# A change to a kernel

A Trainium2 kernel in raw Bass. Each change is traced through the code before it is run; then its result is given, and at the end why.

## The inputs

From the reference program:

~~~python
D_MODEL = 1024
BATCH = 1
SEQ = 256
DEPTH = 2
DEC_BATCH = 8
DEC_SEQ = 1
PAST_LEN = 2048
PAGE_SIZE = 128
D_CONV = D_MODEL // 2
CONV_W = 3
RET_HEADS = 4
RET_DK = 128
RET_DV = 128
D_RET = RET_HEADS * RET_DK
RET_CHUNK = 128
ROPE_BASE = 10000.0
D_FF = 3584
N_EXPERTS = 8
TOP_K = 2
D_EXPERT = 3584
D_PLE = 256
EPS = 1e-6
N_IN = 3 * D_CONV + 4 * D_RET + 2 * D_MODEL
N_DENSE = (DEPTH + 1) // 2
N_MOE = DEPTH // 2
kernel_name = "hybrid_conv_retention_moe_decoder_step"
_drawn_inputs = setup_inputs
def setup_inputs(seed: int = 0) -> dict:
    key = jax.random.key(seed)
    ks = jax.random.split(key, 32)
    f32 = jnp.float32
    nrm = lambda k, shape, scale: jax.random.normal(k, shape, f32) * scale
    gain = lambda k, shape: 1.0 + 0.02 * jax.random.normal(k, shape, f32)
    return {
        "x_prompt": nrm(ks[0], (BATCH, SEQ, D_MODEL), 1.0),
        "x_sample": nrm(ks[1], (DEC_BATCH, DEC_SEQ, D_MODEL), 1.0),
        "state_conv": nrm(ks[2], (DEPTH, DEC_BATCH, CONV_W - 1, D_CONV), 1.0),
        "state_ret": nrm(ks[3], (DEPTH, DEC_BATCH, RET_HEADS, RET_DK, RET_DV), 0.1),
        "p_prompt": nrm(ks[4], (DEPTH, BATCH, SEQ, D_PLE), 1.0),
        "p_sample": nrm(ks[5], (DEPTH, DEC_BATCH, DEC_SEQ, D_PLE), 1.0),
        "norm_mix_g": gain(ks[6], (DEPTH, D_MODEL)),
        "w_in": nrm(ks[7], (DEPTH, D_MODEL, N_IN), D_MODEL ** -0.5),
        "conv_w": nrm(ks[8], (DEPTH, CONV_W, D_CONV), CONV_W ** -0.5),
        "w_conv_out": nrm(ks[9], (DEPTH, D_CONV, D_MODEL), D_CONV ** -0.5),
        "w_ret_out": nrm(ks[10], (DEPTH, RET_HEADS * RET_DV, D_MODEL), (RET_HEADS * RET_DV) ** -0.5),
        "w_o": nrm(ks[11], (DEPTH, D_MODEL, D_MODEL), D_MODEL ** -0.5),
        "norm_ffn_g": gain(ks[12], (DEPTH, D_MODEL)),
        "w_dense_gu": nrm(ks[13], (N_DENSE, D_MODEL, 2 * D_FF), D_MODEL ** -0.5),
        "w_dense_down": nrm(ks[14], (N_DENSE, D_FF, D_MODEL), D_FF ** -0.5),
        "w_router": nrm(ks[15], (N_MOE, D_MODEL, N_EXPERTS), D_MODEL ** -0.5),
        "w_exp_gu": nrm(ks[16], (N_MOE, N_EXPERTS, D_MODEL, 2 * D_EXPERT), D_MODEL ** -0.5),
        "w_exp_down": nrm(ks[17], (N_MOE, N_EXPERTS, D_EXPERT, D_MODEL), D_EXPERT ** -0.5),
        "norm_ple_g": gain(ks[18], (DEPTH, D_MODEL)),
        "w_ple": nrm(ks[19], (DEPTH, D_PLE, D_MODEL), D_PLE ** -0.5),
        "w_ple_gate": nrm(ks[20], (DEPTH, D_MODEL, D_MODEL), D_MODEL ** -0.5),
        "norm_final_g": gain(ks[21], (D_MODEL,)),
    }
def setup_inputs(seed=0):
    import zlib
    import numpy as np
    out = dict(_drawn_inputs(seed))
    spreads = {}
    factors = {'norm_ple_g': 5.186, 'norm_final_g': 2.73}
    for name, (base, spread) in spreads.items():
        noise = np.random.default_rng([zlib.crc32(name.encode()), seed]).standard_normal(out[name].shape)
        drawn = base * np.exp(spread * noise) if base else spread * noise
        out[name] = __import__('jax').numpy.asarray(drawn.astype(out[name].dtype))
    for name, factor in factors.items():
        out[name] = (out[name] * factor).astype(out[name].dtype)
    return out
~~~

## The kernel

This version passes the check below. Parts that the changes do not touch are left out, as marked.

~~~python
import math
import numpy as np
import concourse.bass as bass
from concourse import mybir
from contextlib import ExitStack
D = 1024
SEQ = 256
NB = 8
T = SEQ + NB
KT = D // 128
DC = 512
NH = 4
# ... lines 13 to 15 left out
NE = 8
# ... lines 17 to 22 left out
TT = 88
CH = 2048
RAW, CAST = 6, 3
AHEAD = 2
RING = 3
C_ID, C_ONE, C_CENT = 0, 128, 256
# ... lines 29 to 34 left out
NCONST = C_TRI + TT
# ... lines 36 to 80 left out
ITEMS = 3 * NE
# ... lines 82 to 93 left out
TB = tile_bases()
NORM_OF = {("in", 0): 0, ("ffn", 0): 1, ("ple", 0): 2, ("in", 1): 3, ("ffn", 1): 4, ("ple", 1): 5}
GAIN = {0: 0, 3: 8, 1: 16, 4: 24, 2: 32, 5: 40, 6: 48}
CONVW = 56
def program(nc, A, O):
# ... lines 99 to 102 left out
    with es:
# ... lines 104 to 114 left out
        con = sb("con", [128, NCONST])
# ... lines 116 to 123 left out
        rstd = sb("rstd", [128, T])
# ... lines 125 to 131 left out
        PS = es.enter_context(nc.psum_tensor("PS", [128, 8, 512], F32))
# ... lines 133 to 143 left out
        zt = z[:, :].rearrange("p (t c) -> p t c", c=T)
# ... lines 145 to 172 left out
        yh, yl = xh[:, D:2 * D], xl[:, D:2 * D]
        sel = ph[0:TT, 0:2, :].rearrange("p a t -> p (a t)")[:, 0:384].rearrange("p (i s) -> p i s", i=3)
        selT = pl[:, 0, :]
# ... lines 176 to 191 left out
        tile_ready, tile_taken = sem("tile_ready"), sem("tile_taken")
# ... lines 193 to 195 left out
        pool_chain, dve_chain = sem("pool_chain"), sem("dve_chain")
# ... lines 197 to 217 left out
        psig = sem("psig")
        wr_hi, wr_lo = sem("wr_hi"), sem("wr_lo")
        tok_ready, tokh_done, tokl_done = sem("tok_ready"), sem("tokh_done"), sem("tokl_done")
        logit_ready, route_act, route_dve, rank_ready, routed = (
            sem("logit_ready"), sem("route_act"), sem("route_dve"), sem("rank_ready"), sem("routed"))
# ... lines 223 to 230 left out
        scat_ready, scat_taken, moe_done = sem("scat_ready"), sem("scat_taken"), sem("moe_done")
# ... lines 232 to 234 left out
        sq2_ready, lgT_ready, lgT_done, count_ready = (sem("sq2_ready"), sem("lgT_ready"),
                                                       sem("lgT_done"), sem("count_ready"))
# ... lines 237 to 283 left out
        def _(sp):
# ... lines 285 to 290 left out
            sp.dma_start(con[:, 0:256], A["constants"][:, 0:256]).then_inc(in_id, 16)
# ... lines 292 to 298 left out
            for l in range(DEPTH):
                b = CB[l]
                win = rows(A["w_in"][l], 8)
                if l == 0:
                    for i in range(14):
                        load(b["in"] + i, win[:, :, 256 * i:256 * i + 256])
                        if i == 1:
                            sp.dma_start(con[:, 256:], A["constants"][:, 256:]).then_inc(in_con, 16)
# ... lines 307 to 358 left out
        def _(pool):
            n_chain = [0]
            def link(ins):
                n_chain[0] += 1
                ins.then_inc(pool_chain, 1)
                pool.wait_ge(pool_chain, n_chain[0])
            def squares(norm):
                tiles = {0: 5, 5: 5, 6: 6}.get(norm, KT)
# ... lines 367 to 390 left out
            for l in range(DEPTH):
# ... lines 392 to 405 left out
                pool.wait_ge(tile_taken, t["in"] + 12)
# ... lines 407 to 440 left out
                for j in range(KT):
                    pool.wait_ge(tile_taken, t["ret"] + j + 1)
                    pool.tensor_tensor(zt[:, j, :], zt[:, j, :], zt[:, 16 + j, :], ALU.add).then_inc(m32, 1)
# ... lines 444 to 453 left out
        def dense_act(act, cast, root, split_x):
            b, t = CB[0], TB[0]
            def pair(q, c, tile, turns=0):
                gb = ffn_tiles(q)[0]
                cast(c + AHEAD, turns)
                act.wait_ge(tile_taken, tile + 2 + 12 * turns)
                nc.scalar.activation(gb, gb, ACT.Silu).then_inc(f_silu, 1)
                cast(c + 1 + AHEAD, turns)
# ... lines 462 to 465 left out
            for hf in range(2):
                c0 = b["ffn"] + 22 * hf
                t0 = t[f"gu{hf}"]
                if hf == 0:
                    cast(c0 + AHEAD)
                    root(1)
                    act.wait_ge(tile_taken, t0 + 2)
                    nc.scalar.activation(ffn_tiles(0)[0], ffn_tiles(0)[0], ACT.Silu).then_inc(f_silu, 1)
                    cast(c0 + 1 + AHEAD)
                else:
                    pair(7, c0, t0)
                with act.Fori(0, 2) as it:
                    for q in range(3):
                        pair(7 * hf + 1 + q, c0 + 2 + 2 * q, t0 + 4 + 4 * q, it)
                        hi(7 * hf + q, q, it)
# ... lines 481 to 492 stand in the diff
                if i == 0:
                    root(norm)
                if last and i == 1:
# ... lines 496 to 505 stand in the diff
        def after(eng, sem_, n):
            if not (isinstance(n, int) and n <= 0):
                eng.wait_ge(sem_, n)
        def moe_act(act, cast, root, split_x):
            b = CB[1]["ffn"]
# ... lines 511 to 536 left out
            def full(c, turns, m):
                for s in range(6):
                    cast(c + s + AHEAD, turns)
# ... lines 540 to 543 left out
            def item(it, before):
                t0 = it * MOE_TURNS
                if before is not None:
                    act.wait_ge(y_ready, before + 1)
                    for i in range(2):
                        nc.scalar.activation(yh[:, 512 * i:512 * i + 512], PS[:, i, :], ACT.Copy,
                                             scale=sgate[:, 0:1]).then_inc(yh_done, 1)
                for s in range(4):
                    cast(b + s + AHEAD, t0)
# ... lines 553 to 562 left out
                for s in range(2):
                    cast(b + 40 + s + AHEAD, t0)
            act.wait_ge(routed, 1)
            n = act.value_load(passes[0:1, 0:1], min_val=1, max_val=3)
            last = act.value_load(passes[0:1, 1:2], min_val=NE - 1, max_val=ITEMS - 1)
# ... lines 568 to 570 left out
            with act.Fori(0, last) as before:
                item(before + 1, before)
            act.wait_ge(y_ready, last + 1)
            for i in range(2):
                nc.scalar.activation(yh[:, 512 * i:512 * i + 512], PS[:, i, :], ACT.Copy,
                                     scale=sgate[:, 0:1]).then_inc(yh_done, 1)
            split_x(5)
            ple_act(act, cast, root, split_x, 1, n * (NE * MOE_TURNS))
        def slot_chunk(b, s):
            return (b["conv"] if s < 2 else b["gate"] - 2) + s
        def gate_tile(n):
            return zt[:, 8 + n % 4, :] if n < 8 else zt[:, 8 + n, :]
        @block.scalar
        def _(act):
            def cast(c, turns=0):
                act.wait_ge(raw_landed[c % RAW], 16 * (c // RAW + 1) + 16 * turns)
                if not (isinstance(turns, int) and c + RAW * turns < CAST):
                    act.wait_ge(chunk_begun, RAW * turns + c - CAST + 2)
                nc.scalar.activation(whi[:, c % CAST, :], raw[:, c % RAW, :], ACT.Copy).then_inc(hi_done, 1)
            def split_x(norm, tiles=range(KT)):
                for j in tiles:
                    act.wait_ge(*x_at(norm, j))
                    nc.scalar.activation(xht[:, j, :], x[:, j, :], ACT.Copy,
                                         scale=vec[:, GAIN[norm] + j:GAIN[norm] + j + 1]).then_inc(xh_ready, 1)
# ... lines 595 to 610 left out
            act.wait_ge(tile_taken, 1)
            split_x(0, range(0, 1))
            cast(0)
            split_x(0, range(1, 8))
            cast(1)
            for l in range(DEPTH):
                b, t = CB[l], TB[l]
                mixn = NORM_OF["in", l]
                cast(b["in"] + AHEAD)
                root(mixn)
                for i in range(1, 14):
                    cast(b["in"] + i + AHEAD)
# ... lines 623 to 632 left out
                def sigmoids(s):
                    for n in (2 * s - 4, 2 * s - 3):
                        act.wait_ge(tile_taken, t["gate"] + n + 1)
                        g = gate_tile(n)
                        nc.scalar.activation(g, g, ACT.Sigmoid).then_inc(gsig, 1)
                for s in range(SLOTS):
# ... lines 639 to 659 left out
                    cast(slot_chunk(b, s) + AHEAD)
                    if s > 2:
                        sigmoids(s - 1)
# ... lines 663 to 667 left out
                sigmoids(9)
# ... lines 669 to 672 left out
                def m_round(j):
                    act.wait_ge(m32, 8 * l + j + 1)
                    nc.scalar.activation(frt[:, 8 + j, :], zt[:, j, :], ACT.Copy).then_inc(m_hi, 1)
                def take_pw(j):
                    p = t["pw"] + j
                    act.wait_ge(tile_ready, p + 1)
                    nc.scalar.activation(zt[:, 20 + j, :], PS[:, p % RING, 0:T], ACT.Copy).then_inc(tile_taken, 1)
                for i in range(2):
                    cast(b["ret"] + i + AHEAD)
                    for j in range(4 * i, 4 * i + 4 - i):
                        m_round(j)
                act.wait_ge(tile_taken, t["pw"])
                take_pw(0)
                m_round(7)
                take_pw(1)
                take_pw(2)
                cast(b["pw"] + AHEAD)
                for j in range(3, KT):
# ... lines 691 to 697 stand in the diff
                else:
                    moe_act(act, cast, root, split_x)
            act.wait_ge(stat_ready, 6)
            nc.scalar.activation(frs[:, 0, :], PS[0:TT, 1, 0:3], ACT.Sqrt, bias=epsb[0:TT, :],
# ... lines 702 to 707 left out
        def dense_dve(dve, v, cast, recip, take, split_x):
            b, t = CB[0], TB[0]
            def pair(q, c, p, turns=0, first=False, pos=None):
                gb, ub_, ab = ffn_tiles(q)
                cast(c + AHEAD, turns)
                if first:
                    recip(1)
                for s in range(2):
                    take(p + s, gb[:, s, :], rstd[:, :], turns12=12 * turns)
                if pos is not None:
                    product(q - 1, p - 4, turns)
                cast(c + 1 + AHEAD, turns)
                if pos is not None:
                    rest(q - 1, pos, turns)
                for s in range(2):
                    take(p + 2 + s, ub_[:, s, :], rstd[:, :], turns12=12 * turns)
            def product(q, p, turns=0):
                gb, ub_, ab = ffn_tiles(q)
                dve.wait_ge(f_silu, q + 1 + 3 * turns)
                dve.wait_ge(tile_taken, p + 4 + 12 * turns)
# ... lines 728 to 734 left out
            for hf in range(2):
                c0, t0 = b["ffn"] + 22 * hf, t[f"gu{hf}"]
                pair(7 * hf, c0, t0, first=(hf == 0))
                with dve.Fori(0, 2) as it:
                    for q in range(3):
                        pair(7 * hf + 1 + q, c0 + 2 + 2 * q, t0 + 4 + 4 * q, it, pos=q)
                product(7 * hf + 6, t0 + 24)
# ... lines 742 to 772 stand in the diff
        def moe_dve(dve, v, cast, recip, take, split_x, link, n_chain, newton, more_squares):
            b = CB[1]["ffn"]
            recip_cols = rt[:, 0:3]
            dve.wait_ge(wr_hi, 1)
            v.tensor_tensor(wrl[:, :], wrr[:, :], wrh[:, :].bitcast(F32), ALU.subtract).then_inc(wr_lo, 1)
# ... lines 778 to 782 left out
            link(v.tensor_scalar(rt[:, 232:235], PS[0:TT, 7, 24:27], 1.0 / D, EPS, ALU.mult, ALU.add))
            link(v.reciprocal(rg[:, :, 0], recip_cols))
# ... lines 785 to 793 left out
            mask = rt[:, 150:174].rearrange("p (t e) -> p t e", t=3)
            gm = rt[:, 174:222].rearrange("p (i t e) -> p i t e", i=2, t=3)
            cnt = rt[0:1, 222:232]
            link(v.tensor_tensor(lg, PS[0:TT, 7, 0:24].rearrange("p (t e) -> p t e", t=3),
# ... lines 798 to 808 left out
            link(v.tensor_copy(idf[:, :, :], idx[:, :, :]))
# ... lines 810 to 821 left out
            v.tensor_tensor(mask, eq[:, 0], eq[:, 1], ALU.add).then_inc(route_dve, 1)
# ... lines 823 to 826 left out
            link(v.tensor_scalar(posm[:, :, 0:NE], PS[0:TT, 7, 32:56].rearrange("p (t e) -> p t e", t=3),
                                 10000.0, None, ALU.add))
            link(v.tensor_tensor(posm[:, :, 0:NE], posm[:, :, 0:NE], mask, ALU.mult))
            link(v.tensor_scalar(posm[:, :, 0:NE], posm[:, :, 0:NE], -10000.0, None, ALU.add))
# ... lines 831 to 836 left out
            link(v.tensor_tensor(den, ex[:, :, 0], ex[:, :, 1], ALU.add))
            link(v.reciprocal(rden, den))
            link(v.tensor_tensor(gt, ex, rden.unsqueeze(2).to_broadcast([TT, 3, 2]), ALU.mult))
            for i in range(2):
                link(v.tensor_tensor(gm[:, i], eq[:, i], gt[:, :, i:i + 1].to_broadcast([TT, 3, 8]), ALU.mult))
            for ps in range(3):
                v.tensor_tensor(rg[:, :, 2 + NE * ps:2 + NE * ps + NE], gm[:, 0], gm[:, 1], ALU.add).then_inc(dve_chain, 1)
            n_chain[0] += 3
            dve.wait_ge(count_ready, 1)
            link(v.max(cnt[:, 0:8], PS[0:1, 7, 64:72]))
            link(v.tensor_scalar(cnt[:, 8:9], cnt[:, 0:1], 128.5, 1.0, ALU.is_gt, ALU.add))
            link(v.scalar_tensor_tensor(cnt[:, 9:10], cnt[:, 0:1], 256.5, cnt[:, 8:9], ALU.is_gt, ALU.add))
            v.tensor_scalar(passes[:, 1:2], cnt[:, 9:10], float(NE), -1.0, ALU.mult, ALU.add).then_inc(dve_chain, 1)
            v.tensor_copy(passes[:, 0:1], cnt[:, 9:10]).then_inc(dve_chain, 1)
            for ps in range(1, 3):
                v.tensor_scalar(posm[:, :, NE * ps:NE * ps + NE], posm[:, :, 0:NE], -128.0 * ps, None,
                                ALU.add).then_inc(dve_chain, 1)
            v.tensor_scalar(posm[:, :, ITEMS:ITEMS + 1], posm[:, :, 0:1], -384.0, None, ALU.add).then_inc(dve_chain, 1)
# ... lines 855 to 863 left out
                    v.tensor_tensor(gl[:, 512 * i:512 * i + 512], PS[:, 5 + i, :],
                                    gh[:, 512 * i:512 * i + 512].bitcast(F32), ALU.subtract).then_inc(gl_done, 1)
            def outputs(it):
                for i in range(2):
                    dve.wait_ge(yh_done, it * 2 + i + 1)
# ... lines 869 to 878 stand in the diff
                v.scalar_tensor_tensor(aam, PS[:, 3, :], srs[:, 0:1], sgm, ALU.mult, ALU.mult).then_inc(aa_done, 1)
            def lo(m):
                dve.wait_ge(aTh_done, m + 1)
                v.tensor_tensor(actT_l, PS[:, 4, :], actT_h.bitcast(F32), ALU.subtract).then_inc(aTl_done, 1)
            def full(c, turns, m):
                for s in range(6):
                    if s == 2:
                        lo(m - 1)
                    cast(c + s + AHEAD, turns)
                    if s == 4:
                        product(m)
            def item(it, before):
                t0 = it * MOE_TURNS
                back = (lambda tiles: scattered(before, tiles)) if before is not None else (lambda tiles: None)
                if before is not None:
                    outputs(before)
                cast(b + AHEAD, t0)
                cast(b + 1 + AHEAD, t0)
# ... lines 897 to 900 left out
                cast(b + 2 + AHEAD, t0)
                back((2, 3))
                cast(b + 3 + AHEAD, t0)
# ... lines 904 to 906 left out
                cast(b + 4 + AHEAD, t0)
                back((6, 7))
                dve.wait_ge(selT_ready, it + 1)
                v.tensor_copy(selT, PS[:, 7, 128:128 + T]).then_inc(selT_done, 1)
                select(slice(1, 2) if before is None else it + 1)
                cast(b + 5 + AHEAD, t0)
                lo(it * 7)
                for s in range(2, 6):
                    cast(b + 4 + s + AHEAD, t0)
# ... lines 916 to 922 left out
                for s in range(2):
                    cast(b + 40 + s + AHEAD, t0)
            dve.wait_ge(routed, 1)
            n = dve.value_load(passes[0:1, 0:1], min_val=1, max_val=3)
            last = dve.value_load(passes[0:1, 1:2], min_val=NE - 1, max_val=ITEMS - 1)
            gathered(0)
            turned(0)
            item(0, None)
# ... lines 931 to 937 stand in the diff
                split_x(40, 5, j)
                if j == 4:
                    more_squares()
            ple_dve(dve, v, cast, recip, take, split_x, 1, n * (NE * MOE_TURNS))
        @block.vector
        def _(dve):
            v = nc.vector
            n_chain = [0]
            def link(ins):
                n_chain[0] += 1
                ins.then_inc(dve_chain, 1)
                dve.wait_ge(dve_chain, n_chain[0])
            def cast(c, turns=0):
                dve.wait_ge(hi_done, RAW * turns + c + 1)
                v.tensor_tensor(wlo[:, c % CAST, :], raw[:, c % RAW, :],
                                whi[:, c % CAST, :].bitcast(F32), ALU.subtract).then_inc(lo_done, 1)
            def split_x(n8, norm, j):
                dve.wait_ge(xh_ready, n8 + j + 1)
                v.scalar_tensor_tensor(xlt[:, j, :], x[:, j, :], vec[:, GAIN[norm] + j:GAIN[norm] + j + 1],
                                       xht[:, j, :].bitcast(F32), ALU.mult, ALU.subtract).then_inc(xl_ready, 1)
            def newton(y, ms, last=None):
                link(v.tensor_tensor(ms, ms, y, ALU.mult))
                link(v.scalar_tensor_tensor(ms, ms, -0.5, y, ALU.mult, ALU.mult))
                if last is None:
                    link(v.scalar_tensor_tensor(y, ms, 1.5, y, ALU.add, ALU.mult))
                else:
                    v.scalar_tensor_tensor(y, ms, 1.5, y, ALU.add, ALU.mult).then_inc(last, 1)
            def more_squares():
                v.tensor_tensor(nwt[:, :], x[:, 5, :], x[:, 5, :], ALU.mult).then_inc(dve_chain, 1)
                n_chain[0] += 1
                for j in (6, 7):
                    link(v.tensor_tensor(sq_root[:, :], x[:, j, :], x[:, j, :], ALU.mult))
                    ins = v.tensor_tensor(nwt[:, :], nwt[:, :], sq_root[:, :], ALU.add)
                    if j == 6:
                        link(ins)
                ins.then_inc(sq2_ready, 1)
            def recip(norm):
                k = turn_of(norm)
                dve.wait_ge(root_ready, k + 1)
                v.tensor_scalar(nwt[:, :], PS[:, 3, 0:T], 1.0 / D, EPS, ALU.mult, ALU.add).then_inc(ms_ready, 1)
                link(v.reciprocal(rstd[:, :], sq_root[:, :]))
                dve.wait_ge(ms_ready, k + 1)
                newton(rstd[:, :], nwt[:, :], rstd_ready)
                dve.wait_ge(rstd_ready, k + 1)
            def take(p, dst, in1, op=ALU.mult, turns12=0):
                dve.wait_ge(tile_ready, p + 1 + turns12)
                v.tensor_tensor(dst, PS[:, p % RING, 0:T], in1, op).then_inc(tile_taken, 1)
            v.memset(epsb[:, :], EPS).then_inc(eps_done, 1)
            dve.wait_ge(tile_ready, 1)
            v.tensor_copy(vec[:, 0:56], PS[:, 0, 0:56]).then_inc(tile_taken, 1)
            for j in range(KT):
                dve.wait_ge(tile_ready, 2 + j)
                v.tensor_copy(x[:, j, :], PS[:, (1 + j) % RING, 0:T]).then_inc(tile_taken, 1)
                dve.wait_ge(tile_taken, 2 + j)
            cast(0)
            for j in range(KT):
                split_x(0, 0, j)
# ... lines 995 to 998 left out
            v.tensor_copy(cst[:, :, :, :].rearrange("p l k c -> p (l k c)"), PS[:, 9 % RING, 0:128]).then_inc(tile_taken, 1)
            cast(1)
            dve.wait_ge(in_con, 16)
            for l in range(DEPTH):
                b, t = CB[l], TB[l]
                mixn = NORM_OF["in", l]
                def w_in(i):
                    cast(b["in"] + i + AHEAD)
                    if i == 0:
                        recip(mixn)
                    for s in range(2):
                        take(t["in"] + 2 * i + s, zt[:, 2 * i + s, :], rstd[:, :])
# ... lines 1011 to 1013 left out
                def rope(X, half, n):
                    def tab(a, lo):
                        return a[lo:lo + 64, :].unsqueeze(1).to_broadcast([64, 4, T])
                    if half == 0:
                        v.tensor_tensor(rtmp[0:64], X[64:128], tab(sin, 64), ALU.mult).then_inc(dve_chain, 1)
                        n_chain[0] += 1
                        link(v.tensor_tensor(rtmp[64:128], X[0:64], tab(sin, 0), ALU.mult))
                    else:
                        link(v.tensor_tensor(X, X, cos.unsqueeze(1).to_broadcast([128, 4, T]), ALU.mult))
                        v.tensor_tensor(X, X, rtmp, ALU.add).then_inc(rope_ready, 1)
                        dve.wait_ge(rope_ready, n)
                old = cst[:, l, :, :].rearrange("p k (b w) -> p k b w", w=2)
                def conv(tap):
                    for j in range(4):
# ... lines 1028 to 1032 left out
                        else:
                            v.scalar_tensor_tensor(yp, ub[:, j, tap:tap + SEQ], w, yp, ALU.mult, ALU.add).then_inc(dve_chain, 1)
# ... lines 1035 to 1053 left out
                def gated(s):
                    for n in (2 * s - 4, 2 * s - 3):
                        dve.wait_ge(gsig, 16 * l + n + 1)
                        v.tensor_tensor(zt[:, n, :], zt[:, n, :], gate_tile(n), ALU.mult).then_inc(a_gated, 1)
                for s in range(SLOTS):
                    if 1 <= s < NH + 1:
                        r = 4 * l + s - 1
                        def state(hf):
                            dve.wait_ge(kv_outer, 2 * r + hf + 1)
                            S = St[r % 2][:, 512 * hf:512 * hf + 512]
                            v.scalar_tensor_tensor(S, S, float(np.float32(GAMMA[s - 1])), PS[:, 7, :],
                                                   ALU.mult, ALU.add).then_inc(s_new, 1)
# ... lines 1066 to 1077 left out
                    if s == 7:
                        dve.wait_ge(groot_ready, l + 1)
                        link(v.reciprocal(gstat[:, 1, :], gstat[:, 0, :]))
                        link(v.tensor_scalar(gstat[:, 0, :], PS[0:TT, 3, 0:12], 1.0 / DK, EPS, ALU.mult, ALU.add))
# ... lines 1082 to 1088 left out
                    cast(slot_chunk(b, s) + AHEAD)
# ... lines 1090 to 1098 left out
                    if s < 2:
                        for j in range(4 * s, 4 * s + 4):
                            p = t["conv"] + j
                            dve.wait_ge(tile_ready, p + 1)
                            v.tensor_copy(zt[:, j, :], PS[:, p % RING, 0:T]).then_inc(tile_taken, 1)
                    else:
                        for n in (2 * s - 4, 2 * s - 3):
                            take(t["gate"] + n, gate_tile(n), rstd[:, :])
                def m_rest(j):
                    dve.wait_ge(m_hi, 8 * l + j + 1)
                    v.tensor_tensor(frt[:, 16 + j, :], zt[:, j, :], frt[:, 8 + j, :].bitcast(F32),
                                    ALU.subtract).then_inc(m_lo, 1)
                dve.wait_ge(a_gated, 8 * (l + 1))
                for i in range(2):
                    for j in range(4 * i, 4 * i + 4):
                        if j % 4 == 2:
                            cast(b["ret"] + i + AHEAD)
                        p = t["ret"] + j
                        rg_ = zt[:, 16 + j, :]
                        dve.wait_ge(gsig, 16 * l + 8 + j + 1)
                        dve.wait_ge(tile_ready, p + 1)
                        v.tensor_tensor(rg_, PS[:, p % RING, 0:T], rg_, ALU.mult).then_inc(tile_taken, 1)
                        if j >= 2:
                            m_rest(j - 2)
                m_rest(6)
                m_rest(7)
                cast(b["pw"] + AHEAD)
                dve.wait_ge(tile_taken, t["o"])
# ... lines 1127 to 1139 stand in the diff
                else:
                    moe_dve(dve, v, cast, recip, take, split_x, link, n_chain, newton, more_squares)
            v.tensor_tensor(nwt[:, :], x[:, 6, :], x[:, 6, :], ALU.mult).then_inc(sq2_ready, 1)
            v.tensor_tensor(sq_root[:, :], x[:, 7, :], x[:, 7, :], ALU.mult).then_inc(sq2_ready, 1)
            dve.wait_ge(root_ready, 6)
            link(v.tensor_scalar(frs[:, 2, :], PS[0:TT, 1, 0:3], 1.0 / D, EPS, ALU.mult, ALU.add))
            link(v.reciprocal(frs[:, 1, :], frs[:, 0, :]))
# ... lines 1147 to 1152 left out
        def x_split(n8):
            return xl_ready, [n8 + k + 1 for k in range(KT)]
        def pw_pe(chunk, l):
            b, t = CB[l], TB[l]
            chunk(b["pw"], t["pw"], 2, 8, ph[:, 2 * l:2 * l + 2, :], pl[:, 2 * l:2 * l + 2, :])
        def ple_pe(pe, chunk, stat, l, turns=0):
            b, t = CB[l], TB[l]
            for i in range(4):
                chunk(b["pg"] + i, t["pg"] + 2 * i, 8, 2, xht, xlt, turns=turns,
# ... lines 1162 to 1165 left out
        def moe_pe(pe, ready, three, chunk, stat):
            mm = nc.tensor.matmul
            b = CB[1]["ffn"]
            pe.wait_ge(wr_lo, 1)
            pe.wait_ge(idr_done, 1)
            for k in range(KT):
                pe.wait_ge(xl_ready, 32 + k + 1)
                ins = three(PS[0:NE, 7, 0:T], wrh[:, 8 * k:8 * k + 8], wrl[:, 8 * k:8 * k + 8],
                            xht[:, k, :], xlt[:, k, :], k == 0, k == KT - 1)
            ins.then_inc(lgT_ready, 1)
            pe.wait_ge(lgT_done, 1)
            for i in range(3):
                nc.tensor.transpose(PS[0:TT, 7, 8 * i:8 * i + 8], lgT[:, TT * i:TT * i + TT], con[0:8, C_ID:C_ID + 8])
            pe.wait_ge(sq_ready, 5)
            for i in range(3):
                ins = mm(PS[0:TT, 7, 24 + i:25 + i], sacc[:, TT * i:TT * i + TT], ones[:, 0:1], start=True, stop=True)
            ins.then_inc(logit_ready, 1)
            def places():
                pe.wait_ge(route_dve, 2)
                mask = rt[:, 150:174].rearrange("p (t e) -> p t e", t=3)
                for i in range(3):
                    for j in range(i + 1):
                        ins = mm(PS[0:TT, 7, 32 + 8 * i:40 + 8 * i], tri if j == i else con[0:TT, C_ONE:C_ONE + TT],
                           mask[:, j, :], start=j == 0, stop=j == i)
                ins.then_inc(rank_ready, 1)
                for j in range(3):
                    ins = mm(PS[0:TT, 7, 64:72], con[0:TT, C_ONE:C_ONE + TT], mask[:, j, :], start=j == 0, stop=j == 2)
                ins.then_inc(count_ready, 1)
            for i in range(6):
                for (src, bank, done) in ((xht, 3 + i % 2, tokh_done), (xlt, 5 + i % 2, tokl_done)):
                    if i > 1:
                        pe.wait_ge(done, i - 1)
                    for k in range(4):
                        ins = mm(PS[0:TT, bank, 128 * k:128 * k + 128],
# ... lines 1200 to 1207 stand in the diff
                    for n, tok in enumerate((htok_h, htok_l)):
                        for i in range(3):
                            ins = mm(PS[:, 5 + h, :], sel[:, i, :], tok[:, i, 512 * h:512 * h + 512],
                                     start=n == 0 and i == 0, stop=n == 1 and i == 2)
# ... lines 1212 to 1219 left out
            def up(c, s, bank, turns, done=None):
                ready(c + s, turns)
                for k in range(4):
# ... lines 1223 to 1225 left out
                    ins = mm(PS[:, bank, :], gh[:, 128 * kk:128 * kk + 128], wh, start=kk == 0, stop=False)
                    if k == 0:
                        ins.then_inc(chunk_begun, 1)
                    mm(PS[:, bank, :], gh[:, 128 * kk:128 * kk + 128], wl, start=False, stop=False)
                    ins = mm(PS[:, bank, :], gl[:, 128 * kk:128 * kk + 128], wh, start=False, stop=kk == 7)
                if s == 1:
                    ins.then_inc(done, 1)
            def down(c, turns, first, last):
                for s in range(2):
                    ready(c + s, turns)
                    for k in range(2):
# ... lines 1237 to 1239 left out
                        for h in range(2):
                            at = 1024 * k + 512 * h
                            wh, wl = whi[:, (c + s) % CAST, at:at + 512], wlo[:, (c + s) % CAST, at:at + 512]
                            ins = mm(PS[:, h, :], ah, wh, start=first and kk == 0, stop=False)
                            if k == 0 and h == 0:
                                ins.then_inc(chunk_begun, 1)
                            mm(PS[:, h, :], ah, wl, start=False, stop=False)
                            ins = mm(PS[:, h, :], al, wh, start=False, stop=last and kk == 3)
                if last:
                    ins.then_inc(y_ready, 1)
            def turn(m):
                pe.wait_ge(aa_done, m + 1)
# ... lines 1252 to 1263 stand in the diff
                up(c + 2, 0, 3, turns)
                up(c + 2, 1, 3, turns, u_rdy)
                pe.wait_ge(aTl_done, m)
                down(c + 4, turns, first, False)
            def item(it, before):
                t0 = it * MOE_TURNS
                back = (lambda tiles: scatter(before, tiles)) if before is not None else (lambda tiles: None)
# ... lines 1271 to 1279 left out
                for i in range(3):
                    ins = mm(PS[:, 7, 0:2 + ITEMS], sel[:, i, :].bitcast(F32), rg[:, i, :], start=i == 0, stop=i == 2)
# ... lines 1282 to 1290 left out
                for i in range(3):
                    ins = mm(PS[:, 7, 128 + TT * i:128 + TT * i + TT], sel[:, i, :], idr[0:TT, 0:TT], start=True, stop=True)
# ... lines 1293 to 1298 left out
                    up(b + 10, 1, 2, t0 + j, g_ready)
                    rest(b + 10, t0 + j, it * 7 + 2 + j, False)
                after(pe, scat_taken, it * 8)
                gather(it + 1)
                turn(it * 7 + 6)
                turn_operands(it + 1)
                pe.wait_ge(aTl_done, it * 7 + 7)
                down(b + 40, t0, False, True)
            pe.wait_ge(tile_taken, TB[1]["o"] + 8)
            pe.wait_ge(tokh_done, 6)
            pe.wait_ge(tokl_done, 6)
            gather(0)
            turn_operands(0)
            pe.wait_ge(routed, 1)
            n = pe.value_load(passes[0:1, 0:1], min_val=1, max_val=3)
            last = pe.value_load(passes[0:1, 1:2], min_val=NE - 1, max_val=ITEMS - 1)
            item(0, None)
# ... lines 1316 to 1322 stand in the diff
        def _(pe):
            mm = nc.tensor.matmul
            def ready(c, turns=0):
                pe.wait_ge(lo_done, RAW * turns + c + 1)
            def free(p, turns12=0):
                if p >= RING:
                    pe.wait_ge(tile_taken, p - RING + 1 + turns12)
                return PS[:, p % RING, 0:T]
            def three(out, wh, wl, ah, al, first, last, begins=False):
                ins = mm(out, wh, ah, start=first, stop=False)
                if begins:
                    ins.then_inc(chunk_begun, 1)
                mm(out, wh, al, start=False, stop=False)
                return mm(out, wl, ah, start=False, stop=last)
# ... lines 1337 to 1350 left out
            def stat(norm):
# ... lines 1352 to 1355 left out
                if shared:
                    pe.wait_ge(sq2_ready, 1 + norm // 5)
                    mm(PS[:, 3, 0:T], ones, nwt[:, :], start=True, stop=False)
                mm(PS[:, 3, 0:T], ones, sacc[:, :], start=not shared, stop=True).then_inc(stat_ready, 1)
            pe.wait_ge(in_id, 16)
            pe.wait_ge(in_vec, 64)
            nc.tensor.transpose(PS[:, 0, 0:56], vrow, con[0:56, C_ID:C_ID + 56]).then_inc(tile_ready, 1)
            pe.wait_ge(in_x, 48)
            for j in range(KT):
                out = free(1 + j)
                for i in range(3):
                    ins = nc.tensor.transpose(out[:, TT * i:TT * i + TT], xtok[:, i, 128 * j:128 * j + 128],
                                              con[0:TT, C_ID:C_ID + TT])
# ... lines 1369 to 1371 left out
            nc.tensor.transpose(PS[:, 9 % RING, 128:152], wrow, con[0:24, C_ID:C_ID + 24])
            for l in range(DEPTH):
                for k in range(4):
                    ins = nc.tensor.transpose(PS[:, 9 % RING, (4 * l + k) * 16:(4 * l + k) * 16 + 16],
                                              crow[:, l, 128 * k:128 * k + 128], con[0:16, C_ID:C_ID + 16])
            ins.then_inc(tile_ready, 1)
            for l in range(DEPTH):
                b, t = CB[l], TB[l]
# ... lines 1380 to 1384 left out
                if l == 0:
                    pe.wait_ge(in_p, 64)
                    for j in range(4):
                        for i in range(3):
                            ins = nc.tensor.transpose(PS[:, 4 + j, TT * i:TT * i + TT], ptok[:, i, 128 * j:128 * j + 128],
                                                      con[0:TT, C_ID:C_ID + TT])
# ... lines 1391 to 1394 left out
                pe.wait_ge(ms_ready, turn_of(NORM_OF["in", l]) + 1)
# ... lines 1396 to 1401 left out
                pe.wait_ge(tile_taken, t["in"] + 24)
                for s in range(SLOTS):
# ... lines 1404 to 1439 left out
                    if s < NH:
# ... lines 1441 to 1444 left out
                        mm(PS[:, 4, 256:384], Kt[:, s, 128:256], Qt[:, s, 128:256], start=True, stop=True).then_inc(score_ready, 1)
# ... lines 1446 to 1493 left out
            pe.wait_ge(gdiag_done, KT)
            pe.wait_ge(ms_ready, 5)
            pe.wait_ge(tile_taken, TB[1]["pg"] + 8)
# ... lines 1497 to 1531 left out
~~~

## The check

Each version is built for the chip and then run in the instruction-level simulator with its race detector on. The run must end, and the outputs must be finite and agree with the reference within bounds. A version can fail by a data race, a semaphore race, a deadlock, NaN or inf, wrong values, a read of memory that it has not written, or a refusal by the build. The simulator fills memory that was never written with NaN and refuses most reads of bytes that still belong to an earlier tile. The race detector takes semaphore waits and drains, with what follows from them, as order. Queue order serves between TensorE's matmuls and transposes, except in the row-tile case below; on another engine it does not order a compute instruction's write after an earlier compute instruction's read, whatever the distance. It also counts as data races, when nothing orders them, two engines on one PSUM bank and 32-partition quadrant, reads included; two matmuls from different row tiles of one tiling mode into one bank and quadrant; and two Pool instructions in which different Q7 cores both read or both write the same 16 partitions, the cores being counted from each operand's start partition. A wait on an engine's compute instruction covers its earlier compute instructions. Most reads of SBUF or PSUM bytes last written under another tensor's name are refused, padding included.

## Change 1, to the kernel above

~~~diff
--- before.py
+++ after.py
@@ -481,12 +481,17 @@
                 hi(7 * hf + 6, 6)
                 for i in range(8):
                     cast(c0 + 14 + i + AHEAD)
-                    if hf == 1:
-                        split_x(2, (i,))
+                    if hf == 1 and i > 0:
+                        split_x(2, (i - 1,))
+            split_x(2, (7,))
         def ple_act(act, cast, root, split_x, l, turns=0):
             b, t = CB[l], TB[l]
             last = l == DEPTH - 1
             norm = NORM_OF["ple", l]
+            def sigmoids(i):
+                for j in (2 * i, 2 * i + 1):
+                    act.wait_ge(tile_taken, t["pg"] + j + 1)
+                    nc.scalar.activation(zt[:, 8 + j, :], zt[:, 8 + j, :], ACT.Sigmoid).then_inc(psig, 1)
             for i in range(4):
                 if not (last and i + AHEAD >= 4):
                     cast(b["pg"] + i + AHEAD, turns)
@@ -496,10 +501,9 @@
                     for k in range(KT):
                         nc.scalar.activation(gdiag[:, k, :], ident, ACT.Copy,
                                              scale=vec[:, GAIN[6] + k:GAIN[6] + k + 1]).then_inc(gdiag_done, 1)
-                for s in range(2):
-                    j = 2 * i + s
-                    act.wait_ge(tile_taken, t["pg"] + j + 1)
-                    nc.scalar.activation(zt[:, 8 + j, :], zt[:, 8 + j, :], ACT.Sigmoid).then_inc(psig, 1)
+                if i > 0:
+                    sigmoids(i - 1)
+            sigmoids(3)
             if not last:
                 act.wait_ge(tile_ready, t["pg"] + 8)
                 split_x(3)
@@ -691,7 +695,8 @@
                     take_pw(j)
                 for i in range(4):
                     cast(b["o"] + i + AHEAD)
-                    split_x(NORM_OF["ffn", l], (2 * i, 2 * i + 1))
+                    split_x(NORM_OF["ffn", l], range(max(2 * i - 1, 0), 2 * i + 1))
+                split_x(NORM_OF["ffn", l], (7,))
                 if l == 0:
                     dense_act(act, cast, root, split_x)
                     ple_act(act, cast, root, split_x, 0)
@@ -742,31 +747,34 @@
                 rest(7 * hf + 6, 6)
                 for i in range(8):
                     cast(c0 + 14 + i + AHEAD)
+                    if hf == 1 and i > 0:
+                        split_x(16, 2, i - 1)
                     p = t[f"down{hf}"] + i
                     dve.wait_ge(tile_ready, p + 1)
                     v.tensor_tensor(x[:, i, :], PS[:, p % RING, 0:T], x[:, i, :], ALU.add).then_inc(tile_taken, 1)
                     dve.wait_ge(tile_taken, p + 1)
-                    if hf == 1:
-                        split_x(16, 2, i)
+            split_x(16, 2, 7)
         def ple_dve(dve, v, cast, recip, take, split_x, l, turns=0):
             b, t = CB[l], TB[l]
             last = l == DEPTH - 1
-            for i in range(4):
-                if not (last and i + AHEAD >= 4):
-                    cast(b["pg"] + i + AHEAD, turns)
-                if i == 0:
-                    recip(NORM_OF["ple", l])
-                for s in range(2):
-                    j = 2 * i + s
-                    take(t["pg"] + j, zt[:, 8 + j, :], rstd[:, :])
-                for s in range(2):
-                    j = 2 * i + s
+            def add(i):
+                for j in (2 * i, 2 * i + 1):
                     n = 8 * l + j
                     dve.wait_ge(psig, n + 1)
                     v.tensor_tensor(zt[:, 8 + j, :], zt[:, 20 + j, :], zt[:, 8 + j, :], ALU.mult).then_inc(pprod, 1)
                     dve.wait_ge(pprod, n + 1)
                     v.tensor_tensor(x[:, j, :], x[:, j, :], zt[:, 8 + j, :], ALU.add).then_inc(x_ready, 1)
                     dve.wait_ge(x_ready, n + 1)
+            for i in range(4):
+                if not (last and i + AHEAD >= 4):
+                    cast(b["pg"] + i + AHEAD, turns)
+                if i == 0:
+                    recip(NORM_OF["ple", l])
+                take(t["pg"] + 2 * i, zt[:, 8 + 2 * i, :], rstd[:, :])
+                if i > 0:
+                    add(i - 1)
+                take(t["pg"] + 2 * i + 1, zt[:, 9 + 2 * i, :], rstd[:, :])
+            add(3)
             if not last:
                 for j in range(KT):
                     split_x(24, 3, j)
@@ -869,10 +877,10 @@
                     v.scalar_tensor_tensor(yl[:, 512 * i:512 * i + 512], PS[:, i, :], sgate[:, 0:1],
                                            yh[:, 512 * i:512 * i + 512].bitcast(F32),
                                            ALU.mult, ALU.subtract).then_inc(yl_done, 1)
-            def scattered(it, tiles):
+            def scattered(it, tiles, banks=(5, 6)):
                 for j in tiles:
                     dve.wait_ge(scat_ready, it * 8 + j + 1)
-                    v.tensor_tensor(x[:, j, :], PS[:, 5 + j % 2, 0:T], x[:, j, :], ALU.add).then_inc(scat_taken, 1)
+                    v.tensor_tensor(x[:, j, :], PS[:, banks[j % len(banks)], 0:T], x[:, j, :], ALU.add).then_inc(scat_taken, 1)
             def product(m):
                 dve.wait_ge(u_rdy, m + 1)
                 dve.wait_ge(sg_done, m + 1)
@@ -931,7 +939,7 @@
             with dve.Fori(0, last) as before:
                 item(before + 1, before)
             outputs(last)
-            scattered(last, range(KT))
+            scattered(last, range(KT), (5, 6, 2, 3))
             dve.wait_ge(scat_taken, last * 8 + 8)
             dve.nop().then_inc(moe_done, 1)
             for j in range(KT):
@@ -1127,13 +1135,16 @@
                 fn = NORM_OF["ffn", l]
                 for i in range(4):
                     cast(b["o"] + i + AHEAD)
+                    if i > 0:
+                        split_x(8 * (1 + 3 * l), fn, 2 * i - 1)
                     for j in (2 * i, 2 * i + 1):
                         p = t["o"] + j
                         dve.wait_ge(tile_ready, p + 1)
                         v.tensor_tensor(x[:, j, :], PS[:, p % RING, 0:T], x[:, j, :], ALU.add).then_inc(tile_taken, 1)
                         dve.wait_ge(tile_taken, p + 1)
-                    for j in (2 * i, 2 * i + 1):
-                        split_x(8 * (1 + 3 * l), fn, j)
+                        if j % 2 == 0:
+                            split_x(8 * (1 + 3 * l), fn, j)
+                split_x(8 * (1 + 3 * l), fn, 7)
                 if l == 0:
                     dense_dve(dve, v, cast, recip, take, split_x)
                     ple_dve(dve, v, cast, recip, take, split_x, 0)
@@ -1200,8 +1211,7 @@
                                  src[:, 4 * (i % 2) + k, TT * (i // 2):TT * (i // 2) + TT], idr[:, :],
                                  start=True, stop=True)
                     ins.then_inc(tok_ready, 1)
-                if i == 4:
-                    places()
+            places()
             def gather(it):
                 pe.wait_ge(sel_ready, it * 3 + 3)
                 for h in range(2):
@@ -1252,12 +1262,13 @@
                 for k in range(4):
                     ins = nc.tensor.transpose(PS[:, 4, 128 * k:128 * k + 128], aam[:, 128 * k:128 * k + 128], ident)
                 ins.then_inc(aT_ready, 1)
-            def scatter(it, tiles):
+            def scatter(it, tiles, banks=(5, 6)):
                 for j in tiles:
-                    if j >= 2:
-                        pe.wait_ge(scat_taken, it * 8 + j - 1)
-                    mm(PS[:, 5 + j % 2, 0:T], yh[:, 128 * j:128 * j + 128], selT, start=True, stop=False)
-                    mm(PS[:, 5 + j % 2, 0:T], yl[:, 128 * j:128 * j + 128], selT, start=False, stop=True).then_inc(scat_ready, 1)
+                    out = PS[:, banks[j % len(banks)], 0:T]
+                    if j >= len(banks):
+                        pe.wait_ge(scat_taken, it * 8 + j - len(banks) + 1)
+                    mm(out, yh[:, 128 * j:128 * j + 128], selT, start=True, stop=False)
+                    mm(out, yl[:, 128 * j:128 * j + 128], selT, start=False, stop=True).then_inc(scat_ready, 1)
             def rest(c, turns, m, first):
                 turn(m - 1)
                 pe.wait_ge(aa_done, m)
@@ -1316,7 +1327,7 @@
             with pe.Fori(0, last) as before:
                 item(before + 1, before)
             pe.wait_ge(yl_done, last * 2 + 2)
-            scatter(last, range(KT))
+            scatter(last, range(KT), (5, 6, 2, 3))
             pe.wait_ge(moe_done, 1)
             ple_pe(pe, chunk, stat, 1, n * (NE * MOE_TURNS))
         @block.tensor
~~~

### Trace

1. The diff in order.
- Hunk 1, ACT `dense_act`: `split_x(2, …)` runs one tile late, tile 7 after the `hf` loop (x, xht, xh_ready).
- Hunks 1 and 2, ACT `ple_act`: sigmoids run one `i` late (tile_taken, psig, zt 8..15), so the gdiag writes now precede sigmoids(0).
- Hunk 3, ACT o phase: split tiles 0 | 1,2 | 3,4 | 5,6 | 7.
- Hunk 4, DVE `dense_dve`: split one tile late. DVE `ple_dve`: `add(i-1)` sits between the two takes (psig, pprod, x_ready).
- Hunks 5 and 6, DVE `scattered`: the last call uses banks 5,6,2,3.
- Hunk 7, DVE o phase: split 2i-1 after the cast, split 2i between the two takes.
- Hunk 8, PE: `places()` moves from after i == 4 to after i == 5.
- Hunks 9 and 10, PE `scatter`: banks parameter; the last call uses 5,6,2,3.

2. Dense down, hf = 1: can the pair stall? At i=0 ACT casts c0+16 and DVE casts it, takes tile 0, and waits for its own tile_taken. At i=1 ACT casts c0+17, then splits 0; DVE casts c0+17, then `split_x(16, 2, 0)` waits xh_ready 17. The ACT cast needs chunk c0+15 begun, whose output tile needs the tile three back, taken long before. At i=7 the cast is c0+23, then split 6 on both engines. After the loop comes split 7 with xh_ready 24. Both engines keep the order 0..7, so the counts agree.

3. Is x[i-1] settled when DVE reads it? Iteration i-1 ended with `dve.wait_ge(tile_taken, p + 1)`, and the xht read waits on xh_ready. The first xlt write still follows down tile 0 being ready, hence PE's gate/up reads. The final `split_x(2, (7,))` is at the depth of `for hf`, so it runs once.

4. The o phase, with waits by hand. DVE i=0: cast o+2, take tile 0, split 0 waits xh_ready n8+1. ACT i=0: cast o+2 (needs chunk o+0 begun), then split 0, `range(0, 1)`. Chunk o+0 has no dependence on DVE taking tile 1.
DVE i=1: cast o+3, split 1, take 2, split 2, take 3. ACT i=1: cast o+3, `range(1, 3)`; split 1 needs x1, taken at i=0, and split 2 needs x2, just taken.
i=2: the ACT cast o+4 needs chunk o+2 begun, whose first tile 4 needs tile 1 taken; it is. i=3: cast o+5 needs tile 6 begun, so tile 3 taken; DVE did that at i=1. The tail splits 7 on both. No cycle.

5. Does the earlier xlt[0] write strike something PE still reads? It now precedes the take of tile 1. Each o tile contracts over all of m, so even the older placement wrote xlt[0] while chunks o+1 to o+3 were still to read m; an overlap of xlt with m would not be new here. The older xlt contents were read by projections whose tiles were taken before `dve.wait_ge(tile_taken, t["o"])`.

6. `ple`, layer 0. DVE i=0: cast pg+2, recip, take 0, take 1. ACT i=0: cast, root. DVE i=1: cast pg+3, take 2, add(0) waits psig 1 and 2, take 3. ACT i=1: cast pg+3 (chunk pg+1 begun), sigmoids(0) wait tiles 0 and 1, both taken. Middle trip i=2: ACT cast pg+4 needs chunk pg+2 begun, so tile 4's bank, so tile 1 taken; done. sigmoids(1) need tiles 2 and 3; both were taken by the end of DVE's i=1. add(1) then proceeds. i=3: ACT cast pg+5 needs tile 6 begun, so tile 3 taken. DVE take 6 comes before add(2); PE tile 7 needs tile 4, taken at i=2. sigmoids(3) need tiles 6 and 7, which DVE takes before add(3).

7. `take(t["pg"] + 2 * i + 1, zt[:, 9 + 2 * i, :], …)` equals the old 8+j index. The psig, pprod and x_ready sequences stay 8l+j+1. rstd is rewritten at the next recip, after pprod waits of add(3), and a wait covers DVE's earlier reads. x[j] is written in add after recip's waits, which cover the DVE splits; the ACT splits are covered by the xh_ready waits, and Pool's squares feed root_ready.

8. gdiag in layer 1 no longer follows the sigmoid waits. ACT at i=1 has passed cast pg+3, which needs chunk pg+1 begun, and PE reaches it only after `pe.wait_ge(moe_done, 1)`. MoE readers of any shared bytes are thereby finished. The gdiag allocation is left out, so aliasing beyond that cannot be checked.

9. Final scatter, by hand: j=0 bank 5, j=1 bank 6, j=2 bank 2, j=3 bank 3, j=4 bank 5 after scat_taken last*8+1, j=5 bank 6 after +2, j=6 bank 2 after +3, j=7 bank 3 after +4. DVE uses the same `banks[j % len(banks)]` and waits scat_ready last*8+j+1. Each bank is reused only after its own reader.

10. Are banks 2 and 3 idle when j=2 and j=3 write? Bank 2 held g, bank 3 u. The last are m = last*7+6. PE ran `turn(it*7+6)`, which waits aa_done m+1, the increment of the DVE instruction reading `PS[:, 3, :]`. That DVE step follows `dve.wait_ge(sg_done, m + 1)`, which covers ACT's read of bank 2. No later `up` is issued; the trailing gather and turn_operands use 5 and 6. So no reader is left. The PSUM page of the Trainium skill treats any two engines in one bank and quadrant as a collision; these waits separate them.

11. The following users of banks 2 and 3 are stat(5) and the pg tiles. PE waits moe_done, incremented by a nop after DVE's wait for scat_taken last*8+8. The skill's warning about a nop not marking completion is met, because that explicit wait precedes it. start=True on each first scatter matmul overwrites the columns 0:T that it writes in the bank.

12. `places()` after i=5. PE's last trip waits tokh_done and tokl_done ≥ 4, where i=4 waited ≥ 3. The question is whether the fourth copy sits behind DVE's rank_ready wait; if so PE and DVE would block each other. The token copies and that wait are in left-out lines (511-536, 778-836), so this stays open. It deadlocks only if copy 3 is after the rank_ready wait; copies 4 and 5 may be on either side. Bank 7 itself is safe: `pe.wait_ge(route_dve, 2)` still guards it. Delaying places does not delay the token matmuls that feed the copies, so it removes PE's old dependence of i=5 on route_dve.

13. Weighing. Every shifted split and sigmoid closes with matching counts and no cycle. The riskiest new access is the scatter into bank 3, closed by `pe.wait_ge(aa_done, m + 1)` in `turn`. What remains is the unseen position of the fourth token copy, with a deadlock if it is badly placed. The forecast is a pass.

Verdict before the run: it passes the check (chance of passing: 83 in 100).

### Result

The version failed with a data race.

~~~text
PsumBankConflict: PSUM bank conflict (core 0): DVE READ(PS) and the earlier PE WRITE(PS) both use PSUM bank 7, partitions 0-31, and nothing orders them: the earlier instruction is PE instruction #5546 and engine DVE is only synchronized with PE instructions through #5543.
Prior Instruction I-9314 :  PE Matmult out=[dt.float32@PS_set+3648:[[4096, 88], [1, 8]]] in=[dt.float32@z_set+1766:[[7392, 88], [1, 8]], dt.float32@con_set+128:[[2168, 88], [1, 88]]] start_tensor_calc=False stop_tensor_calc=True tile_size=(128, 128) tile_position=(0, 0)  update:S[count_ready]++1
Current Instruction I-3729 : DVE TensorScalarPtr wait:S[rank_ready]>=1 out=[dt.float32@posm_set:[[75, 88], [25, 3], [1, 8]]] in=[dt.float32@PS_set+3616:[[4096, 88], [1, 24]], 10000] op0=AluOpType.add reverse0=False op1=AluOpType.bypass reverse1=False apply_transpose=False is_tensor_scalar_addr=False is_scalar_tensor_tensor=False is_tensor_tensor_scan=False negate_second_output=False  update:S[dve_chain]++1
~~~

## Trying a fix

Step 12 calls bank 7 safe because of `route_dve`, but that wait only guards what precedes `places()`. The earlier access, PE #5546, writes column 3648 - 3584 = 64 of bank 7: the last of the three count matmuls, which increments `count_ready`. The current access is DVE's `posm` add over columns 32 to 55, waiting only for `rank_ready`. That increment sits on #5543, the last rank matmul, so #5544 to #5546 write the bank unordered with the read. Disjoint columns still conflict. With `places()` at i == 4, the i = 5 token matmuls followed the counts, and a `tok_ready` wait in left-out DVE lines likely covered them; moving the call removed that. DVE must await `count_ready` before its first rank read. A wait there keeps the move.

~~~diff
--- before.py
+++ after.py
@@ -833,4 +833,5 @@
             dve.wait_ge(route_dve, 2)
             dve.wait_ge(rank_ready, 1)
+            dve.wait_ge(count_ready, 1)
             link(v.tensor_scalar(posm[:, :, 0:NE], PS[0:TT, 7, 32:56].rearrange("p (t e) -> p t e", t=3),
                                  10000.0, None, ALU.add))
~~~

`count_ready` is raised by PE #5546, so the wait covers all rank and count matmuls before DVE reads bank 7. The counts need only `mask`, which `route_dve` already covers, and wait for nothing DVE does later, so no cycle arises. The later wait for the same count becomes redundant. The remaining risk is what the stop hid: the final scatter through banks 2 and 3, and the earlier `gdiag` writes, whose allocation is left out. A pass is likelier. Chance of passing: 84 in 100.

The patched version passed the check.

The pass confirms that ordering DVE's rank read after the counts suffices; the patched version was not run on a chip. The added wait cures the fault and keeps the moved `places()`. "DVE must await `count_ready`" is too strong: issuing the count matmuls ahead of the rank matmuls would also order them, because the `rank_ready` increment would then come after both. The earlier `tok_ready` protection is a guess at left-out lines.

## Why change 1 failed

The deciding rule is in the check and the PSUM page of the Trainium skill: two engines in one bank and quadrant must be ordered, disjoint columns included. On a chip an overlap raises `PSUM_COLLISION` and can corrupt the read, so the hazard is real. No run shows whether the two would overlap in time.

The trace in hindsight. Step 12 went wrong. It says "Bank 7 itself is safe: `pe.wait_ge(route_dve, 2)` still guards it". That wait orders PE after DVE's earlier work and says nothing about the read that `rank_ready` releases. The step treated `places()` as one block, although it signals twice: `rank_ready`, then `count_ready`. The printed `tensor_scalar` on `PS[0:TT, 7, 32:56]` and the later `dve.wait_ge(count_ready, 1)` point to the gap, though the waits just before that read were left out. The step also noted what moved ahead of `places()`, but did not ask which DVE ordering its old successors may have supplied. Step 13 took over the error when it named the fourth token copy as all that remained.

Its open deadlock suspicion did not occur: DVE got past `rank_ready` with `places()` last. The patched version keeps that placement and does not hang.

Step 5 closed partly by saying an overlap "would not be new here". No run shows a fault there.

To carry over. When a block of matmuls is moved, check each semaphore inside it separately: any PE write to the same PSUM bank and quadrant after an early signal needs an order against the reader that signal releases. Ask which later signals, now earlier, had supplied that order.
